# A change to a kernel

A Trainium2 kernel in Tile. Each change is traced through the code before it is run; then its result is given, and at the end why.

## The inputs

From the reference program:

~~~python
D_MODEL = 1024
BATCH = 1
SEQ = 256
DEPTH = 1
PLE_DIM = 256
D_FF = 2816
FFN_RES_WEIGHT = 0.5
NORM_EPS = 1e-6
Q_BLOCK = 128
MLA_HEADS = 8
MLA_NOPE = 64
MLA_ROPE = 32
MLA_QK = MLA_NOPE + MLA_ROPE
MLA_V = 64
Q_LORA = 384
KV_LORA = 256
ROPE_BASE = 10000.0
SB_HEADS = 8
SB_HEAD_DIM = 64
SB_WIDTH = SB_HEADS * SB_HEAD_DIM
MLA_WIDTH = MLA_HEADS * MLA_V
COL_CQ = Q_LORA
COL_CKV = KV_LORA
COL_KROPE = MLA_ROPE
COL_SB = 3 * SB_WIDTH
COL_GATES = 2 * D_MODEL
IN_COLS = COL_CQ + COL_CKV + COL_KROPE + COL_SB + COL_GATES
SPLITS = list(np.cumsum([COL_CQ, COL_CKV, COL_KROPE, COL_SB])[:])
CHUNK = 64
EPS = 1e-6
N_HEADS = 16
N_KV_HEADS = 4
HEAD_DIM = 64
ROPE_DIM = HEAD_DIM // 4
ROPE_THETA = 500000.0
IDX_HEADS = 8
IDX_DIM = 64
TOPK_MAX = 256
SSD_D_INNER = 2 * D_MODEL
SSD_HEAD_DIM = 64
SSD_HEADS = SSD_D_INNER // SSD_HEAD_DIM
SSD_GROUPS = 4
SSD_STATE = 128
SSD_CONV = 4
SSD_XBC = SSD_D_INNER + 2 * SSD_GROUPS * SSD_STATE
N_EXPERT_GROUPS = 4
EXPERTS_PER_GROUP = 8
def setup_inputs(seed=0):
    out = dict(first_inputs(seed))
    for name, value in second_inputs(seed + 1).items():
        if name != "x":
            out[name + "_2"] = value
    return out
def setup_inputs(seed=0):
    import zlib
    import numpy as np
    out = dict(_drawn_inputs(seed))
    spreads = {}
    factors = {'ffn1_norm': 2.852,
     'mix_norm': 2.894,
     'q_latent_norm': 5.7,
     'kv_latent_norm': 4.305,
     'q_head_norm': 6.384,
     'k_head_norm': 5.091,
     'ffn2_norm': 3.634,
     'ple_norm': 45.32,
     'q_norm_2': 41.453,
     'k_norm_2': 45.699,
     'idx_k_norm_2': 15.123,
     'conv_b_2': 3.037,
     'ssd_norm_2': 26.608,
     'b_route_group_2': 31.72,
     'b_route_expert_2': 32.536,
     'd_skip_2': 2.889,
     'ffn_norm_2': 8.0}
    for name, (base, spread) in spreads.items():
        noise = np.random.default_rng([zlib.crc32(name.encode()), seed]).standard_normal(out[name].shape)
        drawn = base * np.exp(spread * noise) if base else spread * noise
        out[name] = __import__('jax').numpy.asarray(drawn.astype(out[name].dtype))
    for name, factor in factors.items():
        out[name] = (out[name] * factor).astype(out[name].dtype)
    return out
~~~

## The kernel

This version passes the check below. Parts that the changes do not touch are left out, as marked.

~~~python
import math
from contextlib import ExitStack
import numpy as np
import concourse.bass as bass
import concourse.tile as tile
from concourse import mybir
from concourse.masks import make_identity
from concourse._compat import with_exitstack
F32 = mybir.dt.float32
FR = mybir.dt.float32r
BF = mybir.dt.bfloat16
I32 = mybir.dt.int32
# ... lines 13 to 15 left out
PSUM = bass.MemoryType.PSUM
T = 256
D = 1024
DFF = 2816
# ... lines 20 to 29 left out
def tile_blocks(ctx, tc, a, out, dbg=None):
    nc = tc.nc
    V, S, G, PE = nc.vector, nc.scalar, nc.gpsimd, nc.tensor
    cp = ctx.enter_context(tc.tile_pool(name="consts", bufs=1))
    wp = ctx.enter_context(tc.tile_pool(name="weights", bufs=4))
    hp = ctx.enter_context(tc.tile_pool(name="heap", bufs=1))
    sp = ctx.enter_context(tc.tile_pool(name="small", bufs=8))
    pp = ctx.enter_context(tc.tile_pool(name="psum", bufs=1, space=PSUM))
    NB = {"b4": 25, "b2": 8}
    count = [0]
    def uid(s):
        count[0] += 1
        return f"{s}_{count[0]}"
    def heap(shape, dt=F32, name="x"):
        n = int(np.prod(shape[1:])) * (2 if dt == BF else 4)
        tag = "b2" if n <= 2048 else "b4"
        assert n <= 4096
        return hp.tile(shape, dt, tag=tag, name=uid(name), bufs=NB[tag])
    def small(shape, dt=F32, name="s"):
# ... lines 49 to 56 stand in the diff
        return pp.tile(list(shape), F32, tag="at", name=uid("at"), bufs=2)
    def bc(ap, shape):
        return ap.to_broadcast(shape)
    ident = cp.tile([128, 128], F32, name="ident")
    make_identity(nc, ident)
    ident_b = cp.tile([128, 128], BF, name="ident_b")
    V.tensor_copy(ident_b, ident)
    def select_mask(dt, name, keep, op, base, cm, step):
# ... lines 65 to 76 left out
    def row_bcast(ap, n, name, pool=None):
        t = (pool or cp).tile([128, n], F32, name=name) if pool is None else heap([128, n], name=name)
        G.dma_start(t, bass.AP(tensor=ap.tensor, offset=ap.offset, ap=[[0, 128], [1, n]]))
        return t
# ... lines 81 to 86 left out
        V.tensor_tensor(u, r0, r0, op=ALU.mult)
        V.tensor_tensor(u, u, ms, op=ALU.mult)
        V.tensor_scalar(u, u, -0.5, 1.5, op0=ALU.mult, op1=ALU.add)
        r = small([128, n], name=name)
        V.tensor_tensor(r, r0, u, op=ALU.mult)
        return r
    def new_split(kc, name, width=T):
        n = (kc + 3) // 4
        mk = lambda s: [heap([128, min(4, kc - 4 * i), width], FR, name=f"{name}{s}") for i in range(n)]
        return Split(mk("h"), mk("l"))
    def split_T(src, sx, t, k0, n):
        for j in range(0, n, 4):
            m = min(4, n - j)
            p = tp()
            for c in range(m):
                PE.transpose(p[:, c, :], src[:, (j + c) * 128:(j + c + 1) * 128], ident)
            k = k0 + j
            hi = sx.h[k // 4][:, k % 4:k % 4 + m, t * 128:(t + 1) * 128]
            lo = sx.l[k // 4][:, k % 4:k % 4 + m, t * 128:(t + 1) * 128]
            S.copy(hi, p[:, :m, :])
            V.tensor_tensor(lo, p[:, :m, :], hi.bitcast(F32), op=ALU.subtract)
    def load_w(src, shape, cuts):
        raw = wp.tile([128] + shape, F32, tag="raw", name=uid("raw"), bufs=4)
        nc.sync.dma_start(raw, src)
        res = []
        for cut in cuts:
            part = cut(raw)
            hi = wp.tile(list(part.shape), FR, tag="hi", name=uid("hi"), bufs=5)
            lo = wp.tile(list(part.shape), FR, tag="lo", name=uid("lo"), bufs=5)
            S.copy(hi, part)
            V.tensor_tensor(lo, part, hi.bitcast(F32), op=ALU.subtract)
            res.append((hi, lo))
        return res
    def load_rows(w, k0, kc, n0, nw):
        step = 1 if nw > 512 else 2
        starts = list(range(0, kc, step))
        got = load_w(w_src(w, k0, kc, n0, nw), [kc, nw],
                     [lambda raw, c=c: raw[:, c:min(c + step, kc), :] for c in starts])
        return [(hi, lo, k0 + c, min(step, kc - c)) for (hi, lo), c in zip(got, starts)]
    def w_src(w, k0, kc, n0, nw):
        return w[k0 * 128:(k0 + kc) * 128, n0:n0 + nw].rearrange("(c p) n -> p c n", p=128)
    def mm3(ps, xh, xl, wh, wl, first, last):
# ... lines 129 to 137 stand in the diff
                    for t in range(2):
                        for c in range(m):
                            k = c0 + c
                            mm3(ps[t], sx.hi(k, t), sx.lo(k, t), hi[:, c, :], lo[:, c, :], k == 0, k == KC - 1)
# ... lines 142 to 148 stand in the diff
                mm3(ps[t][nb], sx.hi(k, t), sx.lo(k, t), hi[:, 0, c], lo[:, 0, c], k == 0, k == KC - 1)
        pend = []
        for k0 in range(0, KC, 2):
            for hi, lo, k, _ in load_rows(w, k0, 2, 0, D):
                if k < KC - late:
                    for t in range(2):
                        run(t, hi, lo, k)
                else:
                    pend.append((hi, lo, k))
        for t in range(2):
            for part in pend:
                run(t, *part)
            for nb in range(2):
                consume(t, nb, ps[t][nb])
    def prep(h, gain, name, normal=False):
        sx = new_split(8, name)
        rs, hgs = [], []
        for t in range(2):
            junk = heap([128, D], BF, name="junk")
            ss = small([128, 1], name="ss")
            S.activation(junk, h[t], AF.Square, accum_out=ss)
            hg = heap([128, D], name="hg")
            if normal:
                r = rstd(ss, 1, D)
                V.scalar_tensor_tensor(hg, h[t], r, gain, op0=ALU.mult, op1=ALU.mult)
            else:
                V.tensor_tensor(hg, h[t], gain, op=ALU.mult)
                r = rstd(ss, 1, D)
            split_T(hg, sx, t, 0, 8)
            rs.append(r)
            hgs.append(hg)
        return sx, rs, hgs
    def ffn(h, gain, w_in, w_out):
        sx, r, _ = prep(h, gain, "xf")
        gx = new_split(22, "gx")
        blocks = [(i * 512, min(512, DFF - i * 512)) for i in range(6)]
        for n0, nw in blocks:
            sa = [None, None]
            def on_a(t, bi, n, w, ps):
                sa[t] = heap([128, w], name="sa")
                S.activation(sa[t], ps, AF.Silu, scale=r[t])
            def on_b(t, bi, n, w, ps):
                g = heap([128, w], name="g")
# ... lines 192 to 198 stand in the diff
                hn[t] = heap([128, D], name="h")
            c = slice(nb * 512, nb * 512 + 512)
            V.scalar_tensor_tensor(hn[t][:, c], ps, 0.5, h[t][:, c], op0=ALU.mult, op1=ALU.add)
        gemm_out(gx, w_out, 22, on_o)
        return hn
    def dump(name, t, ap):
        if dbg is not None:
            dbg(name, t, ap)
    def rope_tables():
        inv = cp.tile([128, 16], F32, name="inv")
        G.dma_start(inv, bass.AP(tensor=a["c_inv"].tensor, offset=a["c_inv"].offset, ap=[[0, 128], [1, 16]]))
        pos_i = cp.tile([128, 2], I32, name="pos_i")
        G.dma_start(pos_i, bass.AP(tensor=a["positions"].tensor, offset=a["positions"].offset, ap=[[1, 128], [128, 2]]))
# ... lines 212 to 222 left out
        for _ in range(5):
# ... lines 224 to 229 left out
        V.tensor_tensor(a1, a1, n, op=ALU.add)
# ... lines 231 to 250 left out
    def to_T(src, dst, n, width):
        for j in range(0, n, 4):
            m = min(4, n - j)
            p = tp()
            for c in range(m):
                PE.transpose(p[:width, c, :], src[:, (j + c) * width:(j + c + 1) * width], ident)
            S.copy(dst[:width, j:j + m, :], p[:width, :m, :])
    def softmax_heads(t, groups, score, mask, scale, value, po):
        nk = t + 1
        sums = small([128, 16], name="sums")
        for heads in groups:
            n = len(heads)
            ps = at((128, n, nk * 128))
            for i, hd in enumerate(heads):
                lhsT, rhs = score(hd)
# ... lines 266 to 271 left out
            V.tensor_scalar(nb, mx, -scale, None, op0=ALU.mult)
            pr = heap([128, n, nk * 128], name="prob")
            for i, hd in enumerate(heads):
                S.activation(pr[:, i, :], ps[:, i, :], AF.Exp, bias=nb[:, i:i + 1], scale=scale,
                             accum_out=sums[:, hd:hd + 1])
            pt_ps = tp()
# ... lines 278 to 282 left out
            for i, hd in enumerate(heads):
                for kt in range(nk):
                    PE.matmul(po(hd), pt[:, i * nk + kt, :], value(kt, hd), start=(kt == 0), stop=(kt == nk - 1))
        return sums
    def mixer1(h):
        g_mix = row_bcast(a["mix_norm"], D, "g_mix", hp)
        g_ql = row_bcast(a["q_latent_norm"], 384, "g_ql")
        g_kvl = row_bcast(a["kv_latent_norm"], 256, "g_kvl")
        g_qh = row_bcast(a["q_head_norm"], 96, "g_qh")
        g_kh = row_bcast(a["k_head_norm"], 96, "g_kh")
        cs, sn = rope_tables()
        w_in = a["w_in"]
        sx, r, _ = prep(h, g_mix, "xm")
        cqx = new_split(3, "cq")
        ckx = new_split(2, "ck")
        r_q, r_kv = [None, None], [None, None]
        kr = [None, None]
        def latent(t, ps, w, gain, dst):
            junk = heap([128, w], BF, name="junk")
            ss = small([128, 1], name="ss")
            S.activation(junk, ps, AF.Square, scale=r[t], accum_out=ss)
            cg = heap([128, w], name="cg")
            V.scalar_tensor_tensor(cg, ps, r[t], gain, op0=ALU.mult, op1=ALU.mult)
            split_T(cg, dst, t, 0, w // 128)
            return rstd(ss, 1, w)
        def on_lat(t, bi, n0, nw, ps):
            if bi == 0:
                r_q[t] = latent(t, ps, 384, g_ql, cqx)
            else:
                kr[t] = heap([128, 32], name="kr")
                V.tensor_scalar(kr[t], ps[:, 256:288], r[t], None, op0=ALU.mult)
                r_kv[t] = latent(t, ps[:, :256], 256, g_kvl, ckx)
        gemm(sx, w_in, 8, [(0, 384), (384, 288)], on_lat)
        q_t = [heap([128, 8, 96], name="q") for _ in range(2)]
        k_t = [heap([128, 8, 96], name="k") for _ in range(2)]
        v_t = [heap([128, 8, 64], name="v") for _ in range(2)]
        qT = [heap([128, 8, 128], name="qT") for _ in range(2)]
        kT = [heap([128, 4, 256], name="kT") for _ in range(2)]
        ss_kr = [small([128, 1], name="sskr") for _ in range(2)]
        krr = [heap([128, 1, 32], name="krr") for _ in range(2)]
# ... lines 323 to 327 left out
        def on_q(t, bi, n0, nw, ps):
            q = q_t[t][:, bi * 4:bi * 4 + 4, :]
            pv = ps.rearrange("p (h d) -> p h d", h=4)
            sq = heap([128, 4, 96], name="sq")
            S.activation(sq, pv, AF.Square, scale=r_q[t])
            ss = small([128, 4], name="ss")
            V.tensor_reduce(out=ss, in_=sq, axis=AX.X, op=ALU.add)
            rh = rstd(ss, 4, 96)
            V.tensor_scalar(rh, rh, r_q[t], None, op0=ALU.mult)
            V.tensor_tensor(q, pv, bc(rh[:, :, None], [128, 4, 96]), op=ALU.mult)
            V.tensor_tensor(q, q, bc(g_qh[:, None, :], [128, 4, 96]), op=ALU.mult)
            rope(q[:, :, 64:96], cs[:, t], sn[:, t], 4, 16)
            to_T(q.rearrange("p h d -> p (h d)"), qT[t][:, bi * 4:bi * 4 + 4, :], 4, 96)
        def on_kv(t, bi, n0, nw, ps):
            pv = ps.rearrange("p (h j d) -> p h j d", h=4, j=2)
            k = k_t[t][:, bi * 4:bi * 4 + 4, :]
            S.activation(v_t[t][:, bi * 4:bi * 4 + 4, :], pv[:, :, 1, :], AF.Identity, scale=r_kv[t])
            sq = heap([128, 4, 64], name="sq")
            S.activation(sq, pv[:, :, 0, :], AF.Square, scale=r_kv[t])
            ss = small([128, 4], name="ss")
            V.tensor_reduce(out=ss, in_=sq, axis=AX.X, op=ALU.add)
            V.tensor_scalar(ss, ss, ss_kr[t], None, op0=ALU.add)
            rh = rstd(ss, 4, 96)
            rk = small([128, 4], name="rk")
            V.tensor_scalar(rk, rh, r_kv[t], None, op0=ALU.mult)
            V.tensor_tensor(k[:, :, :64], pv[:, :, 0, :], bc(rk[:, :, None], [128, 4, 64]), op=ALU.mult)
# ... lines 354 to 365 stand in the diff
        def on_sb(t, bi, n0, nw, ps):
            if bi == 2:
                S.activation(sv[t].rearrange("p h d -> p (h d)"), ps, AF.Identity, scale=r[t])
                return
            x = heap([128, 512], name="sbx")
            if bi == 0:
                V.tensor_scalar(x, ps, r[t], 0.125, op0=ALU.mult, op1=ALU.mult)
# ... lines 373 to 382 stand in the diff
            nk = (t + 1) * 128
            sums = softmax_heads(
                t, groups, lambda hd: (qT[t][:96, hd, :], kT[hd // 4][:96, hd % 4, :nk]), (t * 128, m_causal),
                1.0 / math.sqrt(96), lambda kt, hd: v_t[kt][:, hd, :], lambda hd: pov[:, hd, :])
            inv = small([128, 8], name="inv")
            V.reciprocal(inv, sums[:, :8])
            o = heap([128, 8, 64], name="o")
# ... lines 390 to 398 stand in the diff
                acc = dict(start=False, stop=True, skip_group_check=True)
                PE.matmul(ps[:, :256], skT[pr, j, :128], sqT[pr, j, :], start=True, stop=False)
                PE.matmul(ps[:, 256:], skT[pr, j, 128:], sqT[pr, j, 128:], start=False, stop=False)
                PE.matmul(ps[:, :128], ident_b, m_strict, start=False, stop=False)
                PE.matmul(ps[:, 256:], ident_b, m_strict, start=False, stop=True)
                e = heap([128, 384], name="sbe")
                S.activation(e, ps, AF.Abs)
                S.activation(e, e, AF.Exp, scale=-1.0)
                S.activation(e, e, AF.Ln, bias=1.0)
                V.scalar_tensor_tensor(e, ps, 0.0, e, op0=ALU.max, op1=ALU.add)
                PE.matmul(ps[:, :256], neg_suf, e[:, :256], **acc)
                PE.matmul(ps[:, 128:256], neg_one, e[:, 256:], **acc)
# ... lines 411 to 428 stand in the diff
            V.tensor_scalar(rh, r[t], 0.5, None, op0=ALU.mult)
            S.activation(gate[t][bi // 2][:, bi % 2 * 512:bi % 2 * 512 + 512], ps, AF.Tanh, scale=rh)
        gemm(sx, w_in, 8, [(2208 + 512 * i, 512) for i in range(4)], on_gate)
        m = [heap([128, D], name="m") for _ in range(2)]
        def on_mla(t, bi, n0, nw, ps):
            c = slice(n0, n0 + nw)
            V.scalar_tensor_tensor(m[t][:, c], gate[t][0][:, c], 1.0, ps, op0=ALU.add, op1=ALU.mult)
        def on_sbo(t, bi, n0, nw, ps):
            c = slice(n0, n0 + nw)
            V.scalar_tensor_tensor(gate[t][1][:, c], gate[t][1][:, c], 1.0, ps, op0=ALU.add, op1=ALU.mult)
            V.tensor_tensor(m[t][:, c], m[t][:, c], gate[t][1][:, c], op=ALU.add)
            split_T(m[t][:, c], mx, t, n0 // 128, 4)
        mx = new_split(8, "merged")
        halves = [(0, 512), (512, 512)]
        gemm(ox["mla"], a["w_branch_mla"], 4, halves, on_mla)
        gemm(ox["sb"], a["w_branch_sb"], 4, halves, on_sbo)
        hn = [heap([128, D], name="h") for _ in range(2)]
        def on_out(t, nb, ps):
            c = slice(nb * 512, nb * 512 + 512)
            V.scalar_tensor_tensor(hn[t][:, c], ps, 0.5, h[t][:, c], op0=ALU.mult, op1=ALU.add)
        gemm_out(mx, a["w_out"], 8, on_out)
        return hn
    def ple(h):
        pw = [heap([128, D], name="pw") for _ in range(2)]
        px = new_split(2, "p")
        for t in range(2):
            p_in = heap([128, 256], name="p_in")
            nc.sync.dma_start(p_in, a["p"][t * 128:(t + 1) * 128, :])
            split_T(p_in, px, t, 0, 2)
        def on_p(t, bi, n0, nw, ps):
            V.tensor_scalar(pw[t][:, n0:n0 + nw], ps, 0.5, None, op0=ALU.mult)
        halves = [(0, 512), (512, 512)]
        gemm(px, a["w_ple_proj"], 2, halves, on_p)
        sx, r, _ = prep(h, row_bcast(a["ple_norm"], D, "g_ple", hp), "xp")
        hn = [heap([128, D], name="h") for _ in range(2)]
        def on_g(t, bi, n0, nw, ps):
            c = slice(n0, n0 + nw)
            rh = small([128, 1], name="rh")
            V.tensor_scalar(rh, r[t], 0.5, None, op0=ALU.mult)
            g = heap([128, nw], name="pleg")
            S.activation(g, ps, AF.Tanh, scale=rh)
            V.scalar_tensor_tensor(g, g, 1.0, pw[t][:, c], op0=ALU.add, op1=ALU.mult)
            V.tensor_tensor(hn[t][:, c], h[t][:, c], g, op=ALU.add)
        gemm(sx, a["w_ple_gate"], 8, halves, on_g)
# ... lines 473 to 478 left out
        V.tensor_reduce(out=top, in_=eq, axis=AX.X, op=ALU.max)
# ... lines 480 to 482 left out
    def block2(x):
        w_in = a["w_in_2"]
# ... lines 485 to 489 left out
        g_q = row_bcast(a["q_norm_2"], 64, "g_q2")
        g_k = row_bcast(a["k_norm_2"], 64, "g_k2")
        g_ik = row_bcast(a["idx_k_norm_2"], 64, "g_ik2")
        b_dt = row_bcast(a["dt_bias_2"], 32, "b_dt")
        a_neg = row_bcast(a["a_log_2"], 32, "a_neg")
        d_row = row_bcast(a["d_skip_2"], 32, "d_row")
# ... lines 496 to 500 left out
        cw = cp.tile([128, 5, 24], F32, name="cw")
        p = tp()
        PE.transpose(p[:, 0, :120], cw_in, ident[:120, :120])
        V.tensor_scalar(cw.rearrange("p j b -> p (j b)"), p[:, 0, :120], 0.5, None, op0=ALU.mult)
        sx, _, _ = prep(x, row_bcast(a["attn_norm_2"], D, "g_a2", hp), "xa", normal=True)
        iqT = heap([128, 4, 256], name="iqT")
        ikT = heap([128, 1, 256], name="ikT")
        iw = [small([128, 8], name="iw") for _ in range(2)]
        kT2 = heap([128, 4, 256], name="kT2")
        v2 = [heap([128, 4, 64], name="v2") for _ in range(2)]
        qT2 = [heap([128, 4, 256], name="qT2") for _ in range(2)]
        def tok(t):
            return slice(t * 128, (t + 1) * 128)
        def on_iq(t, bi, n0, nw, ps):
            xq = heap([128, 8, 64], name="iq")
            S.copy(xq.rearrange("p h d -> p (h d)"), ps)
            rope(xq[:, :, :16], cs2[:, t], sn2[:, t], 8, 8)
            dump("iq", t, xq)
            to_T(xq.rearrange("p h d -> p (h d)"), iqT[:, :, tok(t)], 4, 128)
        def on_ik(t, bi, n0, nw, ps):
# ... lines 521 to 530 left out
        def head_norm(ps, n, gain, dst):
# ... lines 532 to 536 left out
            rh = rstd(ss, n, 64)
            V.tensor_tensor(dst, pv, bc(rh[:, :, None], [128, n, 64]), op=ALU.mult)
            V.tensor_tensor(dst, dst, bc(gain[:, None, :], [128, n, 64]), op=ALU.mult)
        def on_kv(t, bi, n0, nw, ps):
            S.copy(v2[t].rearrange("p h d -> p (h d)"), ps[:, 256:])
# ... lines 542 to 546 left out
        def on_q(t, bi, n0, nw, ps):
# ... lines 548 to 550 left out
            to_T(q.rearrange("p h d -> p (h d)"), qT2[bi][:, :, tok(t)], 4, 128)
        gemm(sx, w_in, 8, [(1536, 512)], on_iq)
        gemm(sx, w_in, 8, [(2048, 72)], on_ik)
        gemm(sx, w_in, 8, [(1024, 512)], on_kv)
        def same_half(h0, count, n):
            return [range(h0 + i + j, h0 + i + 2 * n + j, 2) for i in range(0, count, 2 * n) for j in range(2)]
        madd = [None, None]
        def choose(t):
# ... lines 559 to 561 left out
            for heads in same_half(0, 8, n):
                ps = at((128, n, nk))
                for i, hd in enumerate(heads):
                    pr = slice(hd % 2 * 64, hd % 2 * 64 + 64)
                    PE.matmul(ps[:, i, :], iqT[pr, hd // 2, tok(t)], ikT[pr, 0, :nk], start=(i == 0), stop=(i == n - 1))
                rel = heap([128, n, nk], name="rel")
                S.activation(rel, ps, AF.Relu, scale=0.125)
                for i, hd in enumerate(heads):
                    if hd == 0:
                        V.tensor_scalar(score, rel[:, i, :], iw[t][:, hd:hd + 1], None, op0=ALU.mult)
                    else:
                        V.scalar_tensor_tensor(score, rel[:, i, :], iw[t][:, hd:hd + 1], score, op0=ALU.mult, op1=ALU.add)
            V.memset(score[:64, nk - 64:], NEG)
            for _ in range(8):
                mx = small([128, 8], name="mx")
                V.max(out=mx, in_=score)
                V.match_replace(out=score, in_to_replace=mx, in_values=score, imm_value=-3.0e38)
            madd[t] = heap([128, nk], BF, name="madd")
            V.tensor_scalar(madd[t], score, -2.0e38, NEG, op0=ALU.is_gt, op1=ALU.mult)
        choose(0)
        choose(1)
        gemm(sx, w_in, 8, [(0, 512), (512, 512)], on_q)
        oax = new_split(8, "oatt")
        def dsa(t):
# ... lines 586 to 592 stand in the diff
                    pr = slice(hd % 2 * 64, hd % 2 * 64 + 64)
                    return qT2[half][pr, hd % 8 // 2, tok(t)], kT2[pr, hd // 4, :nk]
                sums = softmax_heads(t, groups, score, (0, madd[t]), 0.125,
                                     lambda kt, hd: v2[kt][:, hd // 4, :], lambda hd: pov[:, hd % 8, :])
                inv = small([128, 8], name="inv")
                V.reciprocal(inv, sums[:, half * 8:half * 8 + 8])
                o = heap([128, 8, 64], name="o")
                V.tensor_tensor(o, pov, bc(inv[:, :, None], [128, 8, 64]), op=ALU.mult)
                dump(f"att{half}", t, o)
                split_T(o.rearrange("p h d -> p (h d)"), oax, t, half * 4, 4)
        dsa(0)
        dsa(1)
        xs = [heap([128, 2, 512], name="xs") for _ in range(4)]
        bT = heap([128, 4, 256], name="bT")
        cT = heap([128, 4, 256], name="cT")
        def conv_pair(ps, f0):
# ... lines 609 to 615 stand in the diff
            th = heap([128, 2, 256], name="convt")
            S.activation(th, y, AF.Tanh)
            if f0 >= 16:
                dst = (bT if f0 < 20 else cT)[:, f0 % 4:f0 % 4 + 2, :]
                V.scalar_tensor_tensor(dst, th, 1.0, y, op0=ALU.add, op1=ALU.mult)
                return
            V.scalar_tensor_tensor(y, th, 1.0, y, op0=ALU.add, op1=ALU.mult)
            p = tp()
            for t in range(2):
                for i in range(2):
                    PE.transpose(p[:, 2 * t + i, :], y[:, i, tok(t)], ident)
            g, c = f0 // 4, f0 % 4 * 128
            S.copy(xs[g][:, :, c:c + 256], p.rearrange("p (t i) d -> p t (i d)", t=2))
        for b in (4, 5, 0, 1, 2, 3):
            n0 = 4168 + 512 * b
            ps = [mm() for _ in range(2)]
            for k0 in (0, 4):
                for hi, lo, c0, m in load_rows(w_in, k0, 4, n0, 512):
                    for c in range(m):
                        k = c0 + c
                        xh, xl = sx.h[k // 4][:, k % 4, :], sx.l[k // 4][:, k % 4, :]
                        for f in range(4):
                            o = ps[f // 2][:, f % 2 * 256:f % 2 * 256 + 256]
                            s = slice(f * 128, f * 128 + 128)
# ... lines 640 to 642 left out
            for i in range(2):
                conv_pair(ps[i].rearrange("p (i t) -> p i t", i=2), 4 * b + 2 * i)
# ... lines 645 to 647 left out
        def on_dt(t, bi, n0, nw, ps):
            V.tensor_tensor(dtx[:, t, :], ps, b_dt, op=ALU.add)
        gemm(sx, w_in, 8, [(7240, 32)], on_dt)
        e, s2, pl = [heap([128, 2, 32], name="sps") for _ in range(3)]
        V.scalar_tensor_tensor(e, dtx, -1.0, dtx, op0=ALU.mult, op1=ALU.min)
        S.activation(e, e, AF.Exp)
        V.tensor_scalar(pl, e, 2.0, None, op0=ALU.add)
        V.reciprocal(pl, pl)
        V.tensor_tensor(e, e, pl, op=ALU.mult)
        V.tensor_tensor(s2, e, e, op=ALU.mult)
# ... lines 658 to 660 left out
        V.scalar_tensor_tensor(pl, pl, 1.0, e, op0=ALU.add, op1=ALU.mult)
        V.tensor_scalar(dtx, dtx, 0.0, None, op0=ALU.max)
        V.scalar_tensor_tensor(dt, pl, 2.0, dtx, op0=ALU.mult, op1=ALU.add)
        S.activation(a_neg, a_neg, AF.Exp)
        V.tensor_scalar(a_neg, a_neg, -1.0, None, op0=ALU.mult)
        V.tensor_tensor(da, dt, bc(a_neg[:, None, :], [128, 2, 32]), op=ALU.mult)
        for t in range(2):
            dump("dt", t, dt[:, t, :])
        pe_ = at((128, 2, 32))
        PE.matmul(pe_[:, 0, :], upper, da[:, 0, :], start=True, stop=False)
# ... lines 671 to 689 stand in the diff
                PE.matmul(cb_ps[:, 0, :], bT[:, g, tok(t)], cT[:, g, tok(t)], start=True, stop=(t == 0))
                cbm = heap([128, 128], name="cbm")
                if t == 1:
                    PE.matmul(cb_ps[:, 1, :], bT[:, g, tok(0)], cT[:, g, tok(1)], start=False, stop=True)
                    cbo = heap([128, 128], name="cbo")
                    S.copy(cbo, cb_ps[:, 1, :])
                V.tensor_tensor(cbm, cb_ps[:, 0, :], tri, op=ALU.mult)
                ra = heap([128, 8, 128], name="ra")
                G.tensor_tensor(out=ra, in0=bc(tri[:, None, :], [128, 8, 128]),
                                in1=bc(da[:, t, hs, None], [128, 8, 128]), op=ALU.mult)
                M = heap([128, 8, 128], name="M")
                for i in range(2):
                    ps = at((128, 4, 128))
                    PE.matmul(ps, upper, ra[:, 4 * i:4 * i + 4, :], start=True, stop=True)
                    S.activation(M[:, 4 * i:4 * i + 4, :], ps, AF.Exp)
                V.tensor_tensor(M, M, bc(cbm[:, None, :], [128, 8, 128]), op=ALU.mult)
                xv = xs[g][:, t, :].rearrange("p (h d) -> p h d", d=64)
                xdt = heap([128, 8, 64], name="xdt")
                V.tensor_tensor(xdt, xv, bc(dt[:, t, hs, None], [128, 8, 64]), op=ALU.mult)
                y = heap([128, 8, 64], name="y")
                G.tensor_tensor(out=y, in0=xv, in1=bc(d_row[:, hs, None], [128, 8, 64]), op=ALU.mult)
                py = mm()
                pyv = py.rearrange("p (h d) -> p h d", d=64)
                for i in range(8):
                    PE.matmul(pyv[:, i, :], M[:, i, :], xdt[:, i, :], start=(i == 0), stop=(i == 7))
                if t == 0:
                    xw = heap([128, 8, 64], name="xw")
                    G.tensor_tensor(out=xw, in0=xdt, in1=bc(dec[:, 0, hs, None], [128, 8, 64]), op=ALU.mult)
                else:
                    pof = mm()
                    PE.matmul(pof, cbo, xw.rearrange("p h d -> p (h d)"), start=True, stop=True)
                    yo = heap([128, 8, 64], name="yo")
                    V.tensor_tensor(yo, pof.rearrange("p (h d) -> p h d", d=64), bc(dec[:, 1, hs, None], [128, 8, 64]), op=ALU.mult)
                    G.tensor_tensor(out=y, in0=y, in1=yo, op=ALU.add)
# ... lines 724 to 729 stand in the diff
                S.activation(junk, yf, AF.Square, accum_out=ss)
                ry = rstd(ss, 1, 512)
                V.scalar_tensor_tensor(yf, yf, ry, gs, op0=ALU.mult, op1=ALU.mult)
# ... lines 733 to 738 stand in the diff
            c = slice(n0, n0 + nw)
            V.scalar_tensor_tensor(m[t][:, c], gate[t][0][:, c], 1.0, ps, op0=ALU.add, op1=ALU.mult)
        mx2 = new_split(8, "merged")
        def on_ssd(t, nb, ps):
            c = slice(nb * 512, nb * 512 + 512)
            V.scalar_tensor_tensor(gate[t][1][:, c], gate[t][1][:, c], 1.0, ps, op0=ALU.add, op1=ALU.mult)
            V.tensor_tensor(m[t][:, c], m[t][:, c], gate[t][1][:, c], op=ALU.add)
            split_T(m[t][:, c], mx2, t, nb * 4, 4)
        gemm(oax, a["w_attn_branch_2"], 8, [(0, 512), (512, 512)], on_att)
        gemm_out(yx, a["w_ssd_branch_2"], 16, on_ssd)
        hn = [heap([128, D], name="h") for _ in range(2)]
        def on_out(t, nb, ps):
            c = slice(nb * 512, nb * 512 + 512)
# ... lines 752 to 754 left out
    def moe(x):
        rev = cp.tile([128, 8], F32, name="rev")
        G.iota(rev, pattern=[[-1, 8]], base=8, channel_multiplier=0, allow_small_or_imprecise_dtypes=True)
        slots = cp.tile([128, 128], F32, name="slots")
        G.iota(slots, pattern=[[1, 128]], base=0, channel_multiplier=0, allow_small_or_imprecise_dtypes=True)
        before = select_mask(F32, "before", (1.0, 0.0), ALU.is_gt, 0, -1, 1)
# ... lines 761 to 766 left out
        for nm, c0, n in (("b_route_group_2", 0, 4), ("b_route_expert_2", 4, 32)):
            G.dma_start(br[:, c0:c0 + n], bass.AP(tensor=a[nm].tensor, offset=a[nm].offset, ap=[[0, 128], [1, n]]))
        wrh = cp.tile([128, 8, 36], FR, name="wrh")
        wrl = cp.tile([128, 8, 36], FR, name="wrl")
        S.copy(wrh, wr)
        V.tensor_tensor(wrl, wr, wrh.bitcast(F32), op=ALU.subtract)
        sx, _, hf = prep(x, row_bcast(a["ffn_norm_2"], D, "g_moe", hp), "xr", normal=True)
        hfh, hfl = [], []
        for t in range(2):
            hh, hl = heap([128, D], FR, name="hfh"), heap([128, D], FR, name="hfl")
            by_c = lambda z: z.rearrange("p (c q) -> p c q", c=8)
            src = hf[t].rearrange("p (q c) -> p c q", c=8)
            S.copy(by_c(hh), src)
            V.tensor_tensor(by_c(hl), src, by_c(hh).bitcast(F32), op=ALU.subtract)
            hfh.append(hh)
            hfl.append(hl)
        lg = heap([128, 2, 36], name="lg")
        for t in range(2):
            ps = at((128, 36))
            for k in range(8):
                mm3(ps, sx.hi(k, t), sx.lo(k, t), wrh[:, k, :], wrl[:, k, :], k == 0, k == 7)
# ... lines 788 to 791 left out
        V.tensor_reduce(out=gmax, in_=gl, axis=AX.X, op=ALU.max)
# ... lines 793 to 797 left out
        V.tensor_reduce(out=gw, in_=ge, axis=AX.X, op=ALU.add)
# ... lines 799 to 802 left out
        V.tensor_reduce(out=ein, in_=esel.rearrange("p t g e -> p t e g"), axis=AX.X, op=ALU.add)
        tops, ohs = [], []
        for i in range(2):
# ... lines 806 to 808 left out
            tops.append(v)
            ohs.append(o)
# ... lines 811 to 815 left out
        V.tensor_tensor(p2, tops[1], tops[0], op=ALU.subtract)
        S.activation(p2, p2, AF.Exp)
        V.tensor_scalar(p1, p2, 1.0, None, op0=ALU.add)
        V.reciprocal(p1, p1)
        V.tensor_tensor(p1, p1, gw, op=ALU.mult)
        V.tensor_tensor(p2, p2, p1, op=ALU.mult)
# ... lines 822 to 824 left out
        V.tensor_tensor(comb, comb, c2, op=ALU.add)
        for t in range(2):
            dump("ohg", t, oh[:, t, :])
            dump("comb", t, comb[:, t, :])
        pr = at((128, 2, 4))
# ... lines 830 to 833 left out
        V.tensor_tensor(rk, pr, oh, op=ALU.mult)
        slot = small([128, 2], name="slot")
        V.tensor_reduce(out=slot, in_=rk, axis=AX.X, op=ALU.add)
        P = [heap([128, 4, 128], FR, name="perm") for _ in range(2)]
# ... lines 838 to 841 left out
        for t in range(2):
            p = tp()
# ... lines 844 to 846 left out
        cnt = at((128, 4))
# ... lines 848 to 850 left out
        V.tensor_scalar(over, cnt, 128.5, None, op0=ALU.is_gt)
        which = small([128, 2], name="which")
        V.tensor_reduce(out=which[:, 0:1], in_=over, axis=AX.X, op=ALU.max)
        V.tensor_tensor(over, over, slots[:, :4], op=ALU.mult)
        V.tensor_reduce(out=which[:, 1:2], in_=over, axis=AX.X, op=ALU.max)
        which_i = cp.tile([128, 2], I32, name="which_i")
        V.tensor_copy(which_i, which)
        def gather(perm, width):
            per = 1024 // width
            xg = {s: [heap([128, per, width], FR, name=f"xg{s}") for _ in range(8 // per)] for s in "hl"}
            for k in range(8):
                for s, src in (("h", hfh), ("l", hfl)):
                    ps = mm((128, width))
# ... lines 864 to 866 left out
                    if s == "h":
                        S.copy(dst, ps)
# ... lines 869 to 873 left out
        def unit(weights, perm, permT, xg, sl, in_place):
            w_gate, w_up, w_down = weights
            xg, per = xg
            cps = at((128, 8))
# ... lines 878 to 881 left out
            ax = new_split(16, "actx", 128)
            for e0 in range(0, 8, 2):
                got = []
                for wgt in (w_gate, w_up):
                    ps = mm()
                    w = wgt[e0:e0 + 2].rearrange("e (p r) f -> p e (r f)", p=128)
                    for k0 in (0, 4):
                        parts = load_w(w[:, :, k0 * 256:(k0 + 4) * 256], [2, 1024],
                                       [lambda raw, c=c: raw[:, :, c * 256:(c + 2) * 256] for c in (0, 2)])
                        for j, (hi, lo) in enumerate(parts):
                            for c in range(2):
                                k = k0 + 2 * j + c
                                xh, xl = xg["h"][k // per][:, k % per, sl], xg["l"][k // per][:, k % per, sl]
                                f = slice(c * 256, c * 256 + 256)
                                mm3(ps, xh, xl, hi[:, :, f], lo[:, :, f], k == 0, k == 7)
                    got.append(ps)
# ... lines 898 to 900 left out
                for i in range(2):
                    c = slice(i * 256, i * 256 + 256)
                    by_c = act.rearrange("p (c q) -> p q c", c=4)[:, i * 64:i * 64 + 64, :]
                    V.scalar_tensor_tensor(by_c, got[1][:, c].rearrange("p (q c) -> p q c", c=4), cg[:, e0 + i:e0 + i + 1], sa[:, c].rearrange("p (q c) -> p q c", c=4), op0=ALU.mult, op1=ALU.mult)
                split_T(act, ax, 0, e0 * 2, 4)
            yp = [mm() for _ in range(2)]
            wd = w_down.rearrange("e f d -> (e f) d")
            for k0 in range(0, 16, 2):
                r0 = k0 // 4 * 512
                src = wd[r0:r0 + 512, :].rearrange("(p c) n -> p (c n)", p=128)[:, k0 % 4 * D:(k0 % 4 + 2) * D]
                parts = load_w(src, [2048], [lambda raw, c=c: raw[:, c * D:(c + 1) * D] for c in (0, 1)])
                for c, (hi, lo) in enumerate(parts):
                    k = k0 + c
                    for nb in range(2):
                        n = slice(nb * 512, nb * 512 + 512)
                        mm3(yp[nb], ax.hi(k, 0), ax.lo(k, 0), hi[:, n], lo[:, n], k == 0, k == 15)
            yh, yl = heap([128, D], FR, name="yh"), heap([128, D], FR, name="yl")
            for nb in range(2):
                c = slice(nb * 512, nb * 512 + 512)
                S.copy(yh[:, c], yp[nb])
                V.tensor_tensor(yl[:, c], yp[nb], yh[:, c].bitcast(F32), op=ALU.subtract)
            for t in range(2):
                hn = acc[t] if in_place else heap([128, D], name="h")
                for nb in range(2):
                    c = slice(nb * 512, nb * 512 + 512)
                    ps = mm()
# ... lines 927 to 934 left out
        for g in range(4):
            unit([a[n][g] for n in names], lambda t: P[t][:, g, :], lambda t: PT[:, g, t * 128:(t + 1) * 128],
                 xg_all, slice(g * 128, (g + 1) * 128), False)
# ... lines 938 to 940 left out
        with tc.If(flag > 0):
# ... lines 942 to 944 left out
            V.tensor_scalar(sl2, slot, -128.0, None, op0=ALU.add)
            p = tp()
            for t in range(2):
                V.tensor_scalar(P2[:, t, :], slots, sl2[:, t:t + 1], None, op0=ALU.is_equal)
                PE.transpose(p[:, t, :], P2[:, t, :].bitcast(F32), ident)
            V.tensor_copy(PT2, p[:, :2, :])
            xg2 = gather(lambda t: P2[:, t, :], 128)
# ... lines 952 to 963 stand in the diff
    for t in range(2):
        dump("h2", t, h[t])
    h = ffn(h, row_bcast(a["ffn2_norm"], D, "g_f2", hp), a["ffn2_w_in"], a["ffn2_w_out"])
    for t in range(2):
        dump("h3", t, h[t])
    h = ple(h)
    for t in range(2):
        dump("h4", t, h[t])
    h = block2(h)
    for t in range(2):
        dump("x2", t, h[t])
    moe(h)
_SHAPES = {}
def kernel(**inputs):
# ... lines 978 to 981 left out
    def given(name, v):
        arrays[f"in_{name}_dram"] = v
        aps[name] = nc.dram_tensor(f"in_{name}_dram", v.shape, mybir.dt.from_np(v.dtype), kind="ExternalInput").ap()
    for name, v in inputs.items():
        v = np.ascontiguousarray(v)
        while v.ndim > 1 and v.shape[0] == 1:
            v = v.reshape(v.shape[1:])
# ... lines 989 to 994 left out
    out = nc.dram_tensor("out_0_dram", (T, D), F32, kind="ExternalOutput").ap()
    dbg = None
    if kernel.__dict__.get("dbg"):
        made = {}
        def dbg(name, t, ap):
            n = int(np.prod(ap.shape[1:]))
            if name not in made:
                made[name] = nc.dram_tensor(f"dbg_{name}", (T, n), F32, kind="ExternalOutput").ap()
            src = ap if len(ap.shape) == 2 else ap.rearrange("p a b -> p (a b)")
# ... lines 1004 to 1007 left out
    return r.results[0]["out_0_dram"].reshape(1, T, D)
~~~

## The check

Each version is built for the chip and then run in the instruction-level simulator with its race detector on. The run must end, and the outputs must be finite and agree with the reference within bounds. A version can fail by a data race, a semaphore race, a deadlock, NaN or inf, wrong values, a read of memory that it has not written, or a refusal by the build. The simulator fills memory that was never written with NaN and refuses most reads of bytes that still belong to an earlier tile. Tile gives a tile its slot at its first write; tiles of one tag take their slots in the order in which the code first writes them, while other ready work may be reordered; a deadlock over slots is found when the kernel is built. The race detector takes semaphore waits and drains, with what follows from them, as order. Queue order serves between TensorE's matmuls and transposes, except in the row-tile case below; on another engine it does not order a compute instruction's write after an earlier compute instruction's read, whatever the distance. It also counts as data races, when nothing orders them, two engines on one PSUM bank and 32-partition quadrant, reads included; two matmuls from different row tiles of one tiling mode into one bank and quadrant; and two Pool instructions in which different Q7 cores both read or both write the same 16 partitions, the cores being counted from each operand's start partition. A wait on an engine's compute instruction covers its earlier compute instructions. Most reads of SBUF or PSUM bytes last written under another tensor's name are refused, padding included.

## Change 1, to the kernel above

~~~diff
--- before.py
+++ after.py
@@ -49,8 +49,9 @@
         n = int(np.prod(shape[1:])) * 4
         assert n <= 256
         return sp.tile(shape, dt, tag="sm", name=uid(name), bufs=48)
-    def mm(shape=(128, 512)):
-        return pp.tile(list(shape), F32, tag="mm", name=uid("mm"), bufs=4)
+    BANKS = {"mm": 3, "o": 1, "at": 2, "tp": 2}
+    def mm(shape=(128, 512), tag="mm"):
+        return pp.tile(list(shape), F32, tag=tag, name=uid(tag), bufs=BANKS[tag])
     def tp():
         return pp.tile([128, 4, 128], F32, tag="tp", name=uid("tp"), bufs=2)
     def at(shape):
@@ -129,9 +130,9 @@
         PE.matmul(ps, xh, wh, start=first, stop=False)
         PE.matmul(ps, xh, wl, start=False, stop=False)
         PE.matmul(ps, xl, wh, start=False, stop=last)
-    def gemm(sx, w, KC, blocks, consume):
+    def gemm(sx, w, KC, blocks, consume, tag="mm"):
         for bi, (n0, nw) in enumerate(blocks):
-            ps = [mm((128, nw)) for _ in range(2)]
+            ps = [mm((128, nw), tag) for _ in range(2)]
             for k0 in range(0, KC, 4):
                 kc = min(4, KC - k0)
                 for hi, lo, c0, m in load_rows(w, k0, kc, n0, nw):
@@ -142,7 +143,7 @@
             for t in range(2):
                 consume(t, bi, n0, nw, ps[t])
     def gemm_out(sx, w, KC, consume, late=4):
-        ps = [[mm() for _ in range(2)] for _ in range(2)]
+        ps = [[mm(), mm()], [mm(), mm(tag="o")]]
         def run(t, hi, lo, k):
             for nb in range(2):
                 c = slice(nb * 512, nb * 512 + 512)
@@ -192,7 +193,7 @@
                 V.scalar_tensor_tensor(g, ps, r[t], sa[t], op0=ALU.mult, op1=ALU.mult)
                 split_T(g, gx, t, n0 // 128, w // 128)
             gemm(sx, w_in, 8, [(n0, nw)], on_a)
-            gemm(sx, w_in, 8, [(DFF + n0, nw)], on_b)
+            gemm(sx, w_in, 8, [(DFF + n0, nw)], on_b, "at")
         hn = [None, None]
         def on_o(t, nb, ps):
             if nb == 0:
@@ -354,12 +355,6 @@
             V.tensor_tensor(k[:, :, :64], k[:, :, :64], bc(g_kh[:, None, :64], [128, 4, 64]), op=ALU.mult)
             V.tensor_tensor(k[:, :, 64:], bc(krr[t], [128, 4, 32]), bc(rh[:, :, None], [128, 4, 32]), op=ALU.mult)
             to_T(k.rearrange("p h d -> p (h d)"), kT[bi][:, :, t * 128:(t + 1) * 128], 4, 96)
-        gemm(cqx, a["w_q_up"], 3, [(0, 384), (384, 384)], on_q)
-        gemm(ckx, a["w_kv_up"], 2, [(0, 512), (512, 512)], on_kv)
-        for t in range(2):
-            dump("q1", t, q_t[t])
-            dump("k1", t, k_t[t])
-            dump("v1", t, v_t[t])
         sqT = heap([128, 4, 256], name="sqT")
         skT = heap([128, 4, 256], name="skT")
         sv = [heap([128, 8, 64], name="sv") for _ in range(2)]
@@ -373,10 +368,17 @@
             else:
                 V.tensor_scalar(x, ps, r[t], None, op0=ALU.mult)
             to_T(x, (sqT, skT)[bi][:, :, t * 128:(t + 1) * 128], 4, 128)
-        gemm(sx, w_in, 8, [(672 + 512 * i, 512) for i in range(3)], on_sb)
+        for i in range(2):
+            gemm(sx, w_in, 8, [(672 + 512 * i, 512)], lambda t, _, n0, nw, ps: on_sb(t, i, n0, nw, ps))
+        gemm(cqx, a["w_q_up"], 3, [(0, 384), (384, 384)], on_q)
+        gemm(ckx, a["w_kv_up"], 2, [(0, 512), (512, 512)], on_kv)
+        for t in range(2):
+            dump("q1", t, q_t[t])
+            dump("k1", t, k_t[t])
+            dump("v1", t, v_t[t])
         ox = {"mla": new_split(4, "omla"), "sb": new_split(4, "osb")}
         def mla(t):
-            po = mm()
+            po = mm(tag="o")
             pov = po.rearrange("p (h d) -> p h d", h=8)
             n = 4 if t == 0 else 2
             groups = [range(i, i + n) for i in range(0, 8, n)]
@@ -390,9 +392,9 @@
             V.tensor_tensor(o, pov, bc(inv[:, :, None], [128, 8, 64]), op=ALU.mult)
             dump("o_mla", t, o)
             split_T(o.rearrange("p h d -> p (h d)"), ox["mla"], t, 0, 4)
-        def stick():
-            po = [mm(), mm()]
-            for hd in range(8):
+        def stick(h0):
+            po = mm((128, 2, 4, 64), "o")
+            for hd in range(h0, h0 + 4):
                 pr = slice(hd % 2 * 64, hd % 2 * 64 + 64)
                 j = hd // 2
                 ps = at((128, 384))
@@ -411,18 +413,20 @@
                 PE.matmul(ps[:, 256:], neg_suf, e[:, 256:], **acc)
                 w = heap([128, 384], name="sbw")
                 S.activation(w, ps, AF.Exp)
-                c = slice(hd * 64, hd * 64 + 64)
-                PE.matmul(po[0][:, c], w[:, :128], sv[0][:, hd, :], start=True, stop=True)
-                PE.matmul(po[1][:, c], w[:, 128:256], sv[0][:, hd, :], start=True, stop=False)
-                PE.matmul(po[1][:, c], w[:, 256:], sv[1][:, hd, :], start=False, stop=True)
+                i = hd - h0
+                PE.matmul(po[:, 0, i, :], w[:, :128], sv[0][:, hd, :], start=(i == 0), stop=False)
+                PE.matmul(po[:, 1, i, :], w[:, 128:256], sv[0][:, hd, :], start=False, stop=False)
+                PE.matmul(po[:, 1, i, :], w[:, 256:], sv[1][:, hd, :], start=False, stop=(i == 3))
             for t in range(2):
-                o = heap([128, 512], name="o")
-                V.tensor_copy(o, po[t])
-                dump("o_sb", t, o)
-                split_T(o, ox["sb"], t, 0, 4)
+                o = heap([128, 4, 64], name="o")
+                V.tensor_copy(o, po[:, t])
+                dump(f"osb{h0 // 4}", t, o)
+                split_T(o.rearrange("p h d -> p (h d)"), ox["sb"], t, h0 // 2, 2)
         mla(0)
         mla(1)
-        stick()
+        gemm(sx, w_in, 8, [(672 + 1024, 512)], lambda t, _, n0, nw, ps: on_sb(t, 2, n0, nw, ps))
+        stick(0)
+        stick(4)
         gate = [[heap([128, D], name="gate") for _ in range(2)] for _ in range(2)]
         def on_gate(t, bi, n0, nw, ps):
             rh = small([128, 1], name="rh")
@@ -586,7 +590,7 @@
             n = 4 if t == 0 else 2
             nk = (t + 1) * 128
             for half in range(2):
-                po = mm()
+                po = mm(tag="o")
                 pov = po.rearrange("p (h d) -> p h d", h=8)
                 groups = same_half(half * 8, 8, n)
                 def score(hd):
@@ -609,7 +613,7 @@
             y = heap([128, 2, 256], name="conv")
             for i in range(2):
                 f = f0 + i
-                V.tensor_scalar(y[:, i, :], ps[:, i, :], cw[:, 3, f:f + 1], cw[:, 4, f:f + 1], op0=ALU.mult, op1=ALU.add)
+                S.activation(y[:, i, :], ps[:, i, :], AF.Identity, bias=cw[:, 4, f:f + 1], scale=cw[:, 3, f:f + 1])
                 for j in range(1, 4):
                     V.scalar_tensor_tensor(y[:, i, j:], ps[:, i, :T - j], cw[:, 3 - j, f:f + 1], y[:, i, j:],
                                            op0=ALU.mult, op1=ALU.add)
@@ -671,19 +675,9 @@
         PE.matmul(pe_[:, 1, :], tri, da[:, 1, :], start=False, stop=True)
         dec = heap([128, 2, 32], name="dec")
         S.activation(dec, pe_, AF.Exp)
-        zs = [heap([128, 2, 512], name="zs") for _ in range(4)]
-        def on_z(t, bi, n0, nw, ps):
-            th = heap([128, 512], name="zt")
-            S.activation(th, ps, AF.Tanh, scale=0.5)
-            V.scalar_tensor_tensor(zs[bi][:, t, :], th, 1.0, ps, op0=ALU.add, op1=ALU.mult)
-        gemm(sx, w_in, 8, [(2120 + 512 * i, 512) for i in range(4)], on_z)
-        gate = [[heap([128, D], name="gate") for _ in range(2)] for _ in range(2)]
-        def on_gate(t, bi, n0, nw, ps):
-            S.activation(gate[t][bi // 2][:, bi % 2 * 512:bi % 2 * 512 + 512], ps, AF.Tanh, scale=0.5)
-        yx = new_split(16, "yx")
+        ys = [[None, None] for _ in range(4)]
         def ssd(g):
             hs = slice(g * 8, g * 8 + 8)
-            gs = row_bcast(a["ssd_norm_2"][g * 512:(g + 1) * 512], 512, "g_ssd", hp)
             xw = None
             for t in range(2):
                 cb_ps = at((128, 2, 128))
@@ -724,6 +718,11 @@
                 yf = y.rearrange("p h d -> p (h d)")
                 V.tensor_tensor(y, pyv, y, op=ALU.add)
                 dump(f"yssd{g}", t, y)
+                ys[g][t] = yf
+        def gated(g):
+            gs = row_bcast(a["ssd_norm_2"][g * 512:(g + 1) * 512], 512, "g_ssd", hp)
+            for t in range(2):
+                yf = ys[g][t]
                 V.scalar_tensor_tensor(yf, yf, 0.5, zs[g][:, t, :], op0=ALU.mult, op1=ALU.mult)
                 junk = heap([128, 512], BF, name="junk")
                 ss = small([128, 1], name="ss")
@@ -733,6 +732,18 @@
                 split_T(yf, yx, t, g * 4, 4)
         for g in range(4):
             ssd(g)
+        zs = [heap([128, 2, 512], name="zs") for _ in range(4)]
+        def on_z(t, bi, n0, nw, ps):
+            th = heap([128, 512], name="zt")
+            S.activation(th, ps, AF.Tanh, scale=0.5)
+            V.scalar_tensor_tensor(zs[bi][:, t, :], th, 1.0, ps, op0=ALU.add, op1=ALU.mult)
+        gemm(sx, w_in, 8, [(2120 + 512 * i, 512) for i in range(4)], on_z)
+        gate = [[heap([128, D], name="gate") for _ in range(2)] for _ in range(2)]
+        def on_gate(t, bi, n0, nw, ps):
+            S.activation(gate[t][bi // 2][:, bi % 2 * 512:bi % 2 * 512 + 512], ps, AF.Tanh, scale=0.5)
+        yx = new_split(16, "yx")
+        for g in range(4):
+            gated(g)
         gemm(sx, w_in, 8, [(7272 + 512 * i, 512) for i in range(4)], on_gate)
         m = [heap([128, D], name="m") for _ in range(2)]
         def on_att(t, bi, n0, nw, ps):
@@ -952,12 +963,12 @@
             unit([a[n][bass.ds(big, 1)].rearrange("o e p f -> (o e) p f") for n in names], lambda t: P2[:, t, :],
                  lambda t: PT2[:, t, :], xg2, slice(0, 128), True)
             store()
-    h = []
-    for t in range(2):
-        ht = heap([128, D], name="h")
-        (nc.sync, nc.scalar)[t].dma_start(ht, a["x"][t * 128:(t + 1) * 128, :])
-        h.append(ht)
-    h = ffn(h, row_bcast(a["ffn1_norm"], D, "g_f1", hp), a["ffn1_w_in"], a["ffn1_w_out"])
+    h = [heap([128, D], name="h") for _ in range(2)]
+    g_f1 = heap([128, D], name="g_f1")
+    nc.sync.dma_start(h[0], a["x"][:128, :])
+    nc.scalar.dma_start(g_f1, bass.AP(tensor=a["ffn1_norm"].tensor, offset=a["ffn1_norm"].offset, ap=[[0, 128], [1, D]]))
+    nc.sync.dma_start(h[1], a["x"][128:, :])
+    h = ffn(h, g_f1, a["ffn1_w_in"], a["ffn1_w_out"])
     for t in range(2):
         dump("h1", t, h[t])
     h = mixer1(h)
~~~

### Trace

1. The diff, hunk by hunk.
- `mm` gains a `tag`; `BANKS` gives mm 3, o 1, at 2, tp 2.
- `gemm` gains `tag`; `gemm_out` takes three "mm" tiles and one "o".
- `ffn`: the second gemm accumulates in "at".
- `mixer1`: the sb gemm is split in three; two parts move before `w_q_up`, the third goes after `mla(1)`. `po` in `mla` uses "o".
- `stick(h0)`: one bank `po` of (128, 2, 4, 64) for four heads, with new start and stop flags.
- `dsa`: `po` uses "o".
- `conv_pair`: the first tap moves from VectorE to a ScalarE activation.
- `ssd`: the y tiles are kept in `ys`; `on_z`, `gate`, `yx` and the new `gated` come after all four `ssd(g)`.
- The loads of `h` and `g_f1` are rewritten.

2. PSUM space. 3 + 1 + 2 + 2 = 8 banks, each tile at most 2 KiB: (128, 512) F32 is 2048 B, and (128, 2, 4, 64) is 512 * 4 = 2048 B. The Trainium skill's page on PSUM gives 8 banks of 2 KiB. It fits exactly.

3. Can three "mm" slots block a gemm? Block 0 takes slots 0 and 1. In block 1, t=0 takes slot 2 and t=1 takes the slot of block 0's t=0, freed once its consumer has read it. The printed consumers read `ps` with ScalarE or VectorE and ask for "tp", never "mm". In `gemm_out`, the first writes are mm, mm, mm, o, all held until consumption; that is 3 and 1. `ssd` holds `py` and `pof`, two. `unit` holds two in `got`, then two in `yp`, whose reads precede the next `ps = mm()`. No cycle.

4. Slot "o". `mla(0)` frees it with `V.tensor_tensor(o, pov, ...)`, and `mla(1)` then takes it. `stick(0)` takes it after `mla(1)`, and frees it by the two `V.tensor_copy(o, po[:, t])`; `stick(4)` follows. Each holder needs only "at" and "tp" meanwhile. Closed.

5. Accumulation in `stick`. With i=0, `po[:, 0, 0, :]` has start=True and clears the bits of the whole bank over four quadrants. `po[:, 1, 0, :]` with start=False finds clear bits and overwrites; the third matmul adds. For i=1, `po[:, 0, 1, :]` overwrites on clear bits. The last, i=3, ends with stop=True. Does a later start clear an open sum? Only i=0 carries start. Heads h0..h0+3 fill 256 columns, so `split_T(..., h0 // 2, 2)` writes chunks 0:2, then 2:4. Correct.

6. Moved sb gemms. The lambda reads `i` while its own iteration runs, so `on_sb` gets 0, then 1; the third call passes 2 and writes `sv` before `stick` reads it. At `w_q_up`, the printed heap tiles of 4 KiB are h 2, `sx` 4, `cqx` 2, `sqT` and `skT` 2, `q_t` 2, `qT` 2: 14 of 25. In "b2" stand `ckx` 2 and `krr` 2, with `v_t` 2 in the kv gemm, plus temporaries: within 8. Closed on the printed tiles.

7. `conv_pair`. Activation computes func(scale * in + bias) with [128, 1] pointers from `cw`, written before. ScalarE may read PSUM. The next VectorE taps read the same bank and `y`, which Tile orders. Same formula.

8. `ys`. How long do the y tiles live, and in which tag? `y = heap([128, 8, 64], name="y")` is 512 * 4 = 2048 B, and the line `tag = "b2" if n <= 2048 else "b4"` puts it in "b2". `NB = {"b4": 25, "b2": 8}` is untouched. Previously a y was finished inside `ssd(g)` by its own `split_T`. Now `ys[g][t] = yf` is read again only in `gated(g)`, which comes after all four `ssd`. Eight y tiles must therefore coexist.

9. What else is in "b2" then? `dec = heap([128, 2, 32])` is 256 B, hence "b2"; it is read in every `ssd` through `dec[:, 0, hs, None]` and `dec[:, 1, hs, None]`, up to g=3, t=1. Thus 8 y + 1 dec = 9 tiles against 8 slots, before any temporary. The pools of `da` and `dt` are in left-out lines and are not counted.

10. Run by hand, "b2" only.
- g=0, t=0: dec 1, cbm, then xdt, y, xw: at most 4.
- g=0 ends with 2 y + dec = 3.
- g=1, t=0: 3 held, then xdt, y, xw: 6. At t=1: y 3, dec, xw, cbo = 6, cbm 7; after cbm goes, xdt and y bring 8; `yo` takes xdt's slot after the py matmuls. It still moves.
- g=2, t=0: 4 y + dec = 5, then xdt, y, xw: 8. At t=1: y 5, dec 1, xw 1 = 7, and `S.copy(cbo, cb_ps[:, 1, :])` takes the eighth. Then `V.tensor_tensor(cbm, ...)` needs a ninth.

11. Can any of the eight be released first? `xw` and `cbo` are last read by `PE.matmul(pof, cbo, xw...)`, whose result feeds `yo`. Could that matmul run early, being ready, and free both? It needs only cbo, xw and an mm slot, so a reordering might get past this point. The deadlock must then be tested later.

12. At g=3, t=1 the last y needs a slot while the seven earlier y and dec hold all 8. dec's last read is the `yo` of that same trip, and `yo` is itself a "b2" tile first written after y. The seven y wait for `gated`, which needs `zs`; `on_z` first writes `th = heap([128, 512])`, 2048 B, also "b2" and later in the code's order. Tiles of one tag are first written in code order, so neither can jump ahead. No schedule releases anything: a closed cycle. If `da` or `dt` are heap tiles too, it closes earlier.

13. Remaining hunks. `h` and `g_f1` are 4 KiB tiles written by whole-tile DMAs from SP and ACT before `prep` reads them. `gate` and `zs` move later, and their writers still precede their readers. Nothing there.

14. Weighing. The PSUM rearrangement, flags and sb order trace clean. The y lifetimes demand nine "b2" tiles from eight slots on every schedule, and the waits form a ring through `dec`, `y` and the later `zt`. The forecast is a deadlock over slots, found when the kernel is built.

Verdict before the run: it deadlocks (chance of passing: 3 in 100).

### Result

The version deadlocked.

~~~text
DeadlockException: Deadlock detected!
Tile hi_1634_7713 (needed by I-7715, InstTensorCopy from kernel.py::117) is waiting for a slot of tag 'hi' of pool 'weights' (bufs=5); all of that tag's slots are held by hi_1618_7633, hi_1620_7637, hi_1623_7667, hi_1625_7671, hi_1632_7709.
Tile raw_1659_7859 (needed by I-7860, InstDMACopy from kernel.py::111) is waiting for a slot of tag 'raw' of pool 'weights' (bufs=4); all of that tag's slots are held by raw_1631_7707, raw_1636_7741, raw_1645_7783, raw_1650_7817.
Tile at_1571_7500 (needed by I-7501, InstMatmult from kernel.py::697) is waiting for a slot of tag 'at' of pool 'psum' (bufs=2); all of that tag's slots are held by at_1555_7457, at_1567_7493.
Tile cbm_1556_7459 (needed by I-7463, InstTensorTensor from kernel.py::690) is waiting for a slot of tag 'b2' of pool 'heap' (bufs=8); all of that tag's slots are held by cbo_1557_7461, da_1505_7260, dec_1522_7359, dt_1504_7259, xw_1554_7454, y_1530_7377, y_1541_7410, y_1552_7443.
If the tiles on a line above must be live at the same time, raise bufs= for their tag or give some of them another tag.
  line 1016, in kernel: with tile.TileContext(nc) as tc:
~~~

## Trying a fix

Steps 8 to 12 found it: three `y` tiles, `dec`, `xw`, `cbo`, plus `da` and `dt`, hold all 8 "b2" slots when `cbm_1556` asks. The kept outputs need storage outside "b2"; the dead `xs[g][:, t, :]` gives exactly that, without new space.

~~~diff
--- before.py
+++ after.py
@@ -701,5 +701,5 @@
                 xdt = heap([128, 8, 64], name="xdt")
                 V.tensor_tensor(xdt, xv, bc(dt[:, t, hs, None], [128, 8, 64]), op=ALU.mult)
-                y = heap([128, 8, 64], name="y")
+                y = xv
                 G.tensor_tensor(out=y, in0=xv, in1=bc(d_row[:, hs, None], [128, 8, 64]), op=ALU.mult)
                 py = mm()
~~~

`xdt` reads `xv` before the in-place product with `d_row`, so no input is lost. "b2" then needs at most `da`, `dt`, `dec`, `xw`, `cbo`, `cbm`, `xdt`, `yo`: eight. Keeping four `xs` beside `zs`, `sx`, `oax`, the input and two `yx` tiles makes about 20 of 25 "b4" slots. The risk is a later fault in `gated` or the gate gemm that the build never reached. Chance of passing: 88 in 100.

The patched version passed the check.

The pass confirms that taking the `y` tiles out of "b2" removes the deadlock, with the PSUM and `stick` hunks kept; no hunk was tested alone, and the patched version was not run on a chip. The patch cures the fault. It gives up an overlap: the Pool product now overwrites `xv`, so it waits for the read by `xdt`. It also holds each `xs` tile until `gated`. A separate "b4" tile per group might be another place.

## Why change 1 failed

A tile holds its slot until its last use, and tiles of one tag are first written in code order, so a loop may keep no more tiles than its tag can spare. The rule comes from the check and the build's message. Before the change `split_T(yf, yx, ...)` ended each y inside `ssd(g)`; now `gated` keeps it past all four groups. The early release of `xw` and `cbo` fails because `pof` shares the tag of `py`, which comes first and needs `M` times `cbm`.

On a chip. The build stops while the instructions are being ordered, so no program exists and nothing reaches a chip.

The trace in hindsight. The forecast was right, by the real cause; step 8 decided it, naming tag, 2048 B and the longer life.

Step 10 is late by one group: "It still moves" at g=1, t=1 is false, since the six tiles it counts there before `cbm` become eight with `da` and `dt`. Step 9 left those two out as unprinted; step 12 allowed for them.

Step 11's "It needs only cbo, xw and an mm slot" is false: `py` must be written first in tag "mm", and its matmuls wait on `cbm`.

Steps 12 and 14 describe a ring that closes at g=3, t=1; the build never got that far, since it was already stuck at `cbm_1556` in g=1, t=1. The patched version passed with the PSUM, `stick` and sb hunks unchanged, which bears out steps 2 to 6 for the version as a whole.

To carry over. When a change keeps a loop's tiles alive past the loop, compute each tile's bytes to find its tag, count all of them with the tag's other long-lived tiles, and test whether an early release is blocked by first-write order on another tag.
